# A change to a kernel

A Trainium2 kernel in raw Bass. Each change is traced through the code before it is run; then its result is given, and at the end why.

## The inputs

From the reference program:

~~~python
D_MODEL = 2048
BATCH = 1
SEQ = 256
DEPTH = 1
CHUNK = 64
D_MIX = D_MODEL
D_LRU = D_MIX // 2
D_POOL = D_MIX - D_LRU
LRU_HEADS = 16
LRU_HEAD_DIM = D_LRU // LRU_HEADS
CONV_WIDTH = 4
LRU_C = 8.0
POOL_WINDOWS = (2, 4, 8, 16)
POOL_GROUPS = len(POOL_WINDOWS)
POOL_GROUP_DIM = D_POOL // POOL_GROUPS
D_FF = ((8 * D_MODEL + 3 * 256 - 1) // (3 * 256)) * 256
N_MOD = 6
EPS = 1e-6
RET_HEADS = 4
RET_HEAD_DIM = 256
RET_WIDTH = RET_HEADS * RET_HEAD_DIM
RET_CHUNK = 128
RET_ROPE_THETA = 10000.0
MOBA_HEADS = 8
MOBA_HEAD_DIM = 128
MOBA_WIDTH = MOBA_HEADS * MOBA_HEAD_DIM
MOBA_BLOCK = 256
MOBA_TOPK = 3
MOBA_Q_CHUNK = 64
ROPE_THETA = 500000.0
ROT_DIM = MOBA_HEAD_DIM // 4
D_FF_2 = 5632
CONV_WIDTH_2 = 3
IN_SIZES = (RET_WIDTH, RET_WIDTH, RET_WIDTH, RET_WIDTH,
            MOBA_WIDTH, MOBA_WIDTH, MOBA_WIDTH,
            D_MODEL, D_MODEL)
IN_TOTAL = sum(IN_SIZES)
_drawn_inputs = setup_inputs
def setup_inputs(seed=0):
    out = dict(first_inputs(seed))
    for name, value in second_inputs(seed + 1).items():
        if name != "x":
            out[name + "_2"] = value
    return out
def setup_inputs(seed=0):
    import zlib
    import numpy as np
    out = dict(_drawn_inputs(seed))
    spreads = {}
    factors = {'g_norm_mix': 3.073,
     'b_conv': 3.804,
     'b_rg_a': 8.0,
     'b_rg_i': 8.0,
     'g_norm_ffn': 3.075,
     'ret_norm_w_2': 3.356,
     'conv_b_2': 8.0}
    for name, (base, spread) in spreads.items():
        noise = np.random.default_rng([zlib.crc32(name.encode()), seed]).standard_normal(out[name].shape)
        drawn = base * np.exp(spread * noise) if base else spread * noise
        out[name] = __import__('jax').numpy.asarray(drawn.astype(out[name].dtype))
    for name, factor in factors.items():
        out[name] = (out[name] * factor).astype(out[name].dtype)
    return out
~~~

## The kernel

This version passes the check below. Parts that the changes do not touch are left out, as marked.

~~~python
from contextlib import ExitStack
import concourse.bass as bass
import concourse.mybir as mybir
import numpy as np
F32 = mybir.dt.float32
F32R = mybir.dt.float32r
ACT = mybir.ActivationFunctionType
ALU = mybir.AluOpType
AX = mybir.AxisListType
P = 128
T = 256
D = 2048
DB = D // P
SLAB = 256
CHUNKS = 4
KT = DB // CHUNKS
RAW = 8
RING = 4
EPS = 1e-6
D_LRU = D // 2
LRU_HEAD = 64
LB = D_LRU // P
# ... lines 23 to 42 left out
PIECES = DB // 2
EARLY = 2
EARLY_RING = 4
LATE_RING = 2
HALF_SLABS = 8
HALF_CHUNKS = 2 * HALF_SLABS
TENSOR_PARTS = 8
OUT_ADDS = 2 * DB
OUT_ADD_RING, FFN_ADD_RING = 6, 4
def _early(G):
# ... lines 53 to 60 stand in the diff
ADD_AT = [50 + 26 * j // 32 for j in range(OUT_ADDS)] + [CHUNKS * 22 + j for j in range(2 * DB)]
LAST_ADD = {n: ADD_AT[DB * (n - TENSOR_PARTS) + DB - 1] for n in range(TENSOR_PARTS, ADA_PARTS)}
RIDE_SLABS = (LAST_ADD[ADA_PARTS - 1] + 3) // CHUNKS + 1
IN_ORDER = [*range(0, 4), *range(8, 12), *range(4, 8)]
IN2_ORDER = [*range(16, 28), *range(0, 16), *range(28, 44)]
V_SLABS = [*range(8, 12), *range(20, 24)]
PARAMS = {}
_at = 0
for _name, _rows in (
    ("c", DB), ("b_ada", N_MOD * DB), ("g_norm_mix", DB), ("w_conv", CONV * LB), ("b_conv", LB), ("b_rg_a", LB),
    ("b_rg_i", LB), ("lru_lambda", LB), ("ls_pool", LB), ("g_norm_ffn", DB), ("g_norm_final", DB),
    ("attn_norm_w_2", DB), ("ret_norm_w_2", LB), ("ffn_norm_w_2", DB), ("conv_w_2", CONV_2 * 2 * FB),
# ... lines 73 to 89 left out
def build(nc, dram, out):
    ctx = ExitStack()
    def at(name, shape, offset, dt=F32):
# ... lines 93 to 98 left out
    raw = at("raw", [P, RAW, KT, SLAB], place(RAW * KT * SLAB * 4))
    split = at("split", [P, RING, KT, 2, SLAB], place(RING * KT * 2 * SLAB * 4), F32R)
    H_AT = place(DB * 2 * T * 4)
    h_s = at("h_s", [P, DB, 2, T], H_AT, F32R)
    MID = place(DB * 2 * T * 4)
# ... lines 104 to 107 left out
    val4 = at("val4", [P, 4, T], val_at)
# ... lines 109 to 115 left out
    lam_e = at("lam_e", [P, LB], place(32))
    lam_z = at("lam_z", [P, LB], place(32))
    lam_q = at("lam_q", [P, LB], place(32))
    lam_p = at("lam_p", [P, LB], place(32))
    lam_8 = at("lam_8", [P, LB], place(32))
    lam_n8 = at("lam_n8", [P, LB], place(32))
# ... lines 122 to 131 left out
    F = place(0)
    mid_s = at("mid_s", [P, DB, 2, T], MID, F32R)
    rg_a = at("rg_a", [P, LB, P], MID)
    rg_i = at("rg_i", [P, LB, P], MID + 4096)
    a_sq = at("a_sq", [P, LB // 2, T], MID + 4096)
    gate_r = at("gate_r", [P, LB, T], MID + 16384)
    gate_i = at("gate_i", [P, LB, T], MID + 24576)
    qk_r = at("qk_r", [P, RET_HEADS, 2, 2, T], MID)
    o_r = at("o_r", [P, LB, 2, T], MID, F32R)
    v_r = at("v_r", [P, 2, 1024], MID + 16384)
    g_r = at("g_r", [P, LB, T], MID + 24576)
# ... lines 143 to 152 left out
    w_pool = at("w_pool_sb", [P, 4, 2, 256], MID + 8192)
    PAD = CONV - 1
    xr_pad = at("xr_pad", [P, LB, PAD + T], F + 28672)
    lru_t = at("lru_t", [P, LB, T], F + 28672)
    xc = at("xc", [P, LB, T], F + 36960)
# ... lines 158 to 186 left out
    def ada_place(piece):
        first_late = 4 * PIECES
        if piece < first_late:
            return piece % EARLY_RING, piece // EARLY_RING + 1, piece - EARLY_RING + 1
        slot, turn = (piece - first_late) % LATE_RING, (piece - first_late) // LATE_RING
        before = first_late // EARLY_RING
        last = piece - LATE_RING if turn else first_late - EARLY_RING + slot
        return slot, before + turn + 1, last + 1
    def add_slot(j):
        if j < OUT_ADDS:
            slot = j % OUT_ADD_RING
            return add_out[:, slot, :], slot, j // OUT_ADD_RING + 1
        slot = (j - OUT_ADDS) % FFN_ADD_RING
        return add_ffn[:, slot, :], slot, len(range(slot, OUT_ADDS, OUT_ADD_RING)) + (j - OUT_ADDS) // FFN_ADD_RING + 1
# ... lines 201 to 207 stand in the diff
    hi_ready = sem("hi_ready")
    lo_ready = sem("lo_ready")
    chunk_used = sem("chunk_used")
    low_copied = sem("low_copied")
    evacuated = sem("evacuated")
    params_loaded = sem("params_loaded")
    x_loaded = sem("x_loaded")
    side_loaded = sem("side_loaded")
    tables_loaded = sem("tables_loaded")
    ident_loaded = sem("ident_loaded")
    constants = sem("constants")
# ... lines 219 to 231 left out
    mod_ready = sem("mod_ready")
# ... lines 233 to 242 left out
    norm_t = sem("norm_t")
    norm_hi = sem("norm_hi")
    h_ready = sem("h_ready")
# ... lines 246 to 310 left out
    def tiles_of(S):
# ... lines 312 to 315 left out
        return KT
    block = ctx.enter_context(nc.Block())
    @block.sync
    def _(sp):
        sp.dma_start(par[:, :], dram["params"]).then_inc(params_loaded, 16)
        def load(pair, c, src, kt=KT):
            if not (isinstance(pair, int) and pair == 0):
                sp.wait_ge(lo_ready, 2 * CHUNKS * pair + c - RAW + 1)
            sp.dma_start(raw[:, c, 0:kt, :].rearrange("p k n -> p (k n)"), src).then_inc(raw_loaded[c], 16)
        def chunk(w, slab, c):
            return w[bass.ds(slab, 1), c].rearrange("a p n -> p (a n)")
        sp.dma_start(x_t[:, :, :], dram["x_fm"].rearrange("(b p) t -> p b t", p=P)).then_inc(x_loaded, 16)
        def load_ada(slot, n, i):
            part = ADA_ORDER[n]
            src = dram["w_ada"][2 * i * P:2 * i * P + 2 * P, part * ADA_COLS:(part + 1) * ADA_COLS]
            sp.dma_start(ada_slot(slot), src.rearrange("(k p) n -> p k n", p=P)).then_inc(ada_loaded[slot], 16)
        for piece in range(EARLY * PIECES):
# ... lines 333 to 345 stand in the diff
                    load_ada(slot, piece // PIECES, piece % PIECES)
            for j, at in enumerate(ADD_AT):
                if at == G - RAW:
                    where, slot, _ = add_slot(j)
                    if j == 0:
                        sp.wait_ge(chunk_used, CHUNKS * S_OUT)
                    elif j == OUT_ADDS:
                        sp.wait_ge(ada_multiplied, TENSOR_PARTS * PIECES)
                    if OUT_ADD_RING <= j < OUT_ADDS:
                        sp.wait_ge(ada_added, j - OUT_ADD_RING + 1)
                    elif j >= OUT_ADDS + FFN_ADD_RING:
                        sp.wait_ge(ada_added, j - FFN_ADD_RING + 1)
                    part, k = ADA_ORDER[TENSOR_PARTS + j // DB], j % DB
                    src = dram["w_ada"][k * P:(k + 1) * P, part * ADA_COLS:(part + 1) * ADA_COLS] if part < ADA_FIRST \
                        else dram["w_ada_late"][k * P:(k + 1) * P, part - ADA_FIRST]
                    sp.dma_start(where, src).then_inc(add_loaded[slot], 16)
            if G < 2 * HALF_CHUNKS:
                slab, c = _early(G)
                load(G // (2 * CHUNKS), G % (2 * CHUNKS), dram["w_in"][slab, c])
                continue
            S, c = G // CHUNKS, G % CHUNKS
            if S < S_OUT:
                src = dram["w_in"][S, c]
            elif S < S_FFN:
                src = dram["w_out"][S - S_OUT, c]
            else:
# ... lines 372 to 374 left out
                src = (dram["w_ffn_gate"], dram["w_ffn_up"])[s][i, c]
                c = G % CHUNKS
            load(S // 2, CHUNKS * (S % 2) + c, src)
        def stream_ffn(wa, wb, wd, first, done):
            for g, gu, n, down, kt, pairs in groups(first):
                with sp.Fori(done if g == 0 else 0, n) as i:
                    for c in range(2 * CHUNKS):
                        load(i + gu // 2, c, chunk((wa, wb)[c // CHUNKS], i + pairs, c % CHUNKS))
                with sp.Fori(0, OUT_SLABS // 2) as i:
                    for c in range(2 * CHUNKS):
                        load(i + down // 2, c, chunk(wd[g], i * 2 + c // CHUNKS, c % CHUNKS), kt)
        stream_ffn(dram["w_ffn_gate"], dram["w_ffn_up"], [dram[f"w_ffn_down{g}"] for g in range(3)], S_FFN,
                   done_pairs - S_FFN // 2)
        with sp.Fori(0, IN2_SLABS // 2) as i:
            for c in range(2 * CHUNKS):
                load(i + S_IN2 // 2, c, chunk(dram["w_in_2"], i * 2 + c // CHUNKS, c % CHUNKS))
        with sp.Fori(0, OUT_SLABS // 2) as i:
            for c in range(2 * CHUNKS):
                w = (dram["w_ret_up_2"], dram["w_moba_up_2"])[c // 2 % 2]
                load(i + S_MERGE // 2, c, chunk(w, i * 2 + c // CHUNKS, c % 2))
        with sp.Fori(0, OUT_SLABS // 2) as i:
            for c in range(2 * CHUNKS):
                load(i + S_OUT2 // 2, c, chunk(dram["w_out_2"], i * 2 + c // CHUNKS, c % CHUNKS))
        stream_ffn(dram["w_ffn_a_2"], dram["w_ffn_b_2"], [dram[f"w_ffn_down_2{g}"] for g in range(3)], S_FFN2, 0)
        for j, (at, n) in enumerate(OUT_BLOCKS):
            sp.wait_ge(out_ready, j + 1)
            sp.dma_start(out.rearrange("(b p) t -> p b t", p=P)[:, at:at + n, :], out_t[:, at:at + n, :])\
              .then_inc(stored, 16)
        sp.wait_ge(stored, 16 * len(OUT_BLOCKS))
    @block.gpsimd
    def _(pool):
        pool.memset(ones[:, :], 1.0).then_inc(constants, 1)
        pool.memset(rg_a[:, :, :], 0.0).then_inc(constants, 1)
        pool.memset(rg_i[:, :, :], 0.0).then_inc(constants, 1)
        pool.memset(xr_pad[:, :, 0:PAD], 0.0).then_inc(constants, 1)
        pool.memset(pool_x[:, :, :, 0:WPAD], 0.0).then_inc(constants, 1)
# ... lines 411 to 423 stand in the diff
        pool.dma_start(decay[:, :, :], dram["decay"]).then_inc(tables_loaded, 16)
        pool.dma_start(cmask[:, :], dram["cmask"]).then_inc(tables_loaded, 16)
        half = ROT // 2
        for j in range(8):
            pool.wait_ge(qkv_stored, j + 1)
            if j >= 1:
                pool.wait_ge(rotated, j)
            pair = qk_m[0:ROT, 2 * (j % 4):2 * (j % 4) + 2, j // 4, :]
            pool.dma_start(turned_m[0:half, :, :], pair[half:ROT]).then_inc(swapped, 16)
            pool.dma_start(turned_m[half:ROT, :, :], pair[0:half]).then_inc(swapped, 16)
    @block.tensor
    def _(pe):
        def slab(S, s, acts, kt=KT, guard=None, tok=False, rides=False, after=None):
            if not (isinstance(S, int) and S < 2):
                pe.wait_ge(evacuated, evac_count_of(S) - 1)
            for c in range(CHUNKS):
                if guard is not None:
                    guard(c)
                multiply(CHUNKS * S + c, c, s, acts, c * kt, kt, c == 0, c == CHUNKS - 1, tok)
# ... lines 443 to 446 left out
        def multiply(G, slot, s, acts, k0, kt, first, last, tok=False, ready=None):
            pe.wait_ge(lo_ready, G + 1)
            for k in range(kt):
                if ready is not None:
                    pe.wait_ge(h_ready, ready + k + 1)
                start, stop = first and k == 0, last and k == kt - 1
                for b in range(2):
                    if tok:
                        pe.matmul(ps[:, s, b, :], acts[:, k0 + k, 0, b * P:(b + 1) * P],
                                  split[:, slot, k, :, :].rearrange("p h n -> p (h n)"), start=start, stop=False)
                    else:
                        pe.matmul(ps[:, s, b, :], split[:, slot, k, 0, b * P:(b + 1) * P],
                                  acts[:, k0 + k, :, :].rearrange("p h t -> p (h t)"), start=start, stop=False)
                for b in range(2):
                    if tok:
                        mm = pe.matmul(ps[:, s, b, 0:SLAB], acts[:, k0 + k, 1, b * P:(b + 1) * P],
                                       split[:, slot, k, 0, :], start=False, stop=stop)
                    else:
                        mm = pe.matmul(ps[:, s, b, 0:T], split[:, slot, k, 1, b * P:(b + 1) * P],
                                       acts[:, k0 + k, 0, :], start=False, stop=stop)
            mm.then_inc(chunk_used, 1)
        offset = [HALF_SLABS]
        def evac_count_of(S):
            return S + offset[0]
        def multiply_ada(piece):
            n, i = piece // PIECES, piece % PIECES
            slot, times, _ = ada_place(piece)
            if i == 0 and n >= 2:
                pe.wait_ge(mod_ready, n - 1)
            pe.wait_ge(ada_loaded[slot], 16 * times)
            src = ada_slot(slot)
            for e in range(2):
                k = 2 * i + e
                for h in range(2):
                    g = 32 * (2 * h + e)
                    mm = pe.matmul(pm[2 + n % 2][g:g + 1, :], c_act[:, k:k + 1], src[:, e, 512 * h:512 * h + 512],
                                   start=(i == 0), stop=(i == PIECES - 1))
            mm.then_inc(ada_multiplied, 1)
        def turn_ada(n):
            pe.wait_ge(row_copied, n + 1)
            for j in range(4):
                mm = pe.matmul(pm[2 + n % 2][:, 2 * j:2 * j + 2], row[:, j * P:(j + 1) * P], sel[:, :],
                               start=True, stop=True)
            mm.then_inc(ada_turned, 1)
        def turn_sums(n):
            pe.wait_ge(ada_added, DB * (n - TENSOR_PARTS + 1))
            pe.wait_ge(mod_ready, n - 1)
            sums = ada_sums(n)
            for j in range(8):
                block = sums[:, j * P:(j + 1) * P] if ADA_ORDER[n] < ADA_FIRST else \
                    sums.rearrange("q (p j) -> q j p", j=8)[:, j, :]
                mm = pe.matmul(pm[2 + n % 2][:, j:j + 1], block, ones[:, 0:1], start=True, stop=True)
            mm.then_inc(ada_turned, 1)
        def ride_along(G):
            for r, at in enumerate(RIDE_AT):
# ... lines 502 to 508 stand in the diff
                    turn_sums(n)
        def sum_squares(n):
            pe.wait_ge(ssq_added, SSQ_BEFORE[n] + OUT_SLABS)
            if n == 2:
                pe.wait_ge(gf_added, OUT_SLABS)
                pe.matmul(pm[1][:, T:2 * T], ones[:, :], ssq_gf[:, 0, :], start=True, stop=False)
                pe.matmul(pm[1][:, T:2 * T], ones[:, :], ssq_gf[:, 1, :], start=False, stop=True)
            pe.matmul(pm[1][:, 0:T], ones[:, :], ssq[:, 0, :], start=True, stop=False)
            pe.matmul(pm[1][:, 0:T], ones[:, :], ssq[:, 1, :], start=False, stop=True).then_inc(ssq_summed, 1)
        def closing(S, s, acts, kt, n, turn):
            pe.wait_ge(evacuated, evac_count_of(S) - 1)
            for c in range(CHUNKS):
                G = CHUNKS * S + c
# ... lines 522 to 533 left out
                mm.then_inc(chunk_used, 1)
# ... lines 535 to 552 left out
        def normed(k, n=None):
            def guard(c):
                if n is not None and c == 2:
                    sum_squares(n)
                pe.wait_ge(h_ready, DB * k + KT * (c + 1))
            return guard
        pe.wait_ge(constants, 1)
        pe.wait_ge(c_ready, 1)
        pe.wait_ge(rows_ready, 7)
        for piece in range(EARLY * PIECES):
            multiply_ada(piece)
            if piece == 4:
                sum_squares(0)
            if piece % PIECES == PIECES - 1:
                turn_ada(piece // PIECES)
        def gates(q):
            pe.wait_ge(conv_ready, q + 1)
            if q == 0:
                pe.wait_ge(side_loaded, 16 * 5)
            if q >= 1:
                pe.wait_ge(gates_read, q)
            for b in range(2):
                blk = 2 * q + b
                pe.matmul(pm[b][:, 0:T], rg_a[:, blk, :], xc[:, blk, :], start=True, stop=True)
                mm = pe.matmul(pm[b][:, T:2 * T], rg_i[:, blk, :], xc[:, blk, :], start=True, stop=True)
            mm.then_inc(gates_mm, 1)
        def pool_product(g):
            pe.wait_ge(pooled, g + 1)
            if g == 0:
                pe.wait_ge(gates_read, 4)
            else:
                pe.wait_ge(pool_ready, g)
            for b in range(2):
                for k in range(2):
                    mm = pe.matmul(pm[0][:, b * T:(b + 1) * T], w_pool[:, g, k, b * P:(b + 1) * P],
                                   pool_x[:, g, k, WPAD:], start=(k == 0), stop=(k == 1))
            mm.then_inc(pool_mm, 1)
        def half_slab(E, after=None):
            if E >= 2:
# ... lines 592 to 604 stand in the diff
            else:
                slab(S_IN + q, q % 2, h_s, rides=True)
            if 1 <= q <= 4:
                gates(q - 1)
            if q == 6:
                pool_product(0)
            if 8 <= q <= 10:
                pool_product(q - 7)
        def mixed(c):
            pe.wait_ge(pool_ready if c < 2 else y_ready, 2 * (c % 2 + 1))
        for q in range(OUT_SLABS - 1):
            slab(S_OUT + q, q % 2, mid_s, guard=mixed if q == 0 else None, rides=True)
        closing(S_OUT + OUT_SLABS - 1, 1, mid_s, KT, 1, 0)
        def first_pair(gu):
            for i in range(2 * CHUNKS):
# ... lines 620 to 622 left out
                multiply(G, G % RING, s, h_s, c * KT, KT, c == 0, c == CHUNKS - 1,
                         ready=DB + c * KT if s == 0 else None)
        def ffn(first, k_h, n_sq, h_s, mid_s, n_in=None):
            for g, gu, n, down, kt, pairs in groups(first):
                done = 0
                if g == 0:
# ... lines 629 to 631 left out
                    for i in range(first == S_FFN, done):
                        for s in range(2):
                            slab(gu + 2 * i + s, s, h_s, guard=normed(k_h, n_in) if i + s == 0 else None,
                                 rides=first == S_FFN)
                with pe.Fori(done, n) as i:
                    slab(i * 2 + gu, 0, h_s)
                    slab(i * 2 + gu + 1, 1, h_s)
                def hidden(c):
                    pe.wait_ge(mid_ready, (first == S_FFN2) * (FB // 2) + pairs + -(-kt * (c + 1) // 2))
                slab(down, 0, mid_s, kt, guard=hidden)
                slab(down + 1, 1, mid_s, kt)
                ends = first == S_FFN2 and g == len(FFN_GROUPS) - 1
                with pe.Fori(1, OUT_SLABS // 2 - ends) as i:
                    slab(i * 2 + down, 0, mid_s, kt)
                    slab(i * 2 + down + 1, 1, mid_s, kt)
                if ends:
                    slab(down + OUT_SLABS - 2, 0, mid_s, kt)
                    closing(down + OUT_SLABS - 1, 1, mid_s, kt, n_sq, 1)
        ffn(S_FFN, 1, 2, h_s, mid_s)
# ... lines 651 to 700 left out
        for q in range(IN2_SLABS):
            slab(S_IN2 + q, q % 2, h_s, guard=normed(2) if q == 0 else None, tok=q in V_SLABS,
# ... lines 703 to 723 left out
        with pe.Fori(0, OUT_SLABS) as m:
            for s, acts in ((0, o_r), (1, o_m)):
                pe.wait_ge(evacuated, m * 2 + HALF_SLABS + S_MERGE + s - 1)
                for c in range(2):
                    multiply(m * CHUNKS + CHUNKS * S_MERGE + 2 * s + c, 2 * s + c, s, acts, c * KT, KT, c == 0, c == 1)
        offset[0] = HALF_SLABS + OUT_SLABS
        def merged(c):
            pe.wait_ge(merged_ready, 2 * (c + 1))
        for q in range(2):
            slab(S_OUT2 + q, q, h_s, guard=merged if q == 0 else None)
        with pe.Fori(1, OUT_SLABS // 2) as i:
            slab(i * 2 + S_OUT2, 0, h_s)
            slab(i * 2 + S_OUT2 + 1, 1, h_s)
        ffn(S_FFN2, 3, 4, mid_s, h_s, n_in=3)
    @block.scalar
    def _(act):
        def convert(pair, s, c, kt=KT):
            G = 2 * CHUNKS * pair + CHUNKS * s + c
            act.wait_ge(raw_loaded[CHUNKS * s + c], 16 * (pair + 1))
            if not (isinstance(pair, int) and G < RING):
                act.wait_ge(chunk_used, G - RING + 1)
            act.activation(split[:, c, 0:kt, 0, :], raw[:, CHUNKS * s + c, 0:kt, :], ACT.Copy).then_inc(hi_ready, 1)
        def copy_low(E, s, used):
            act.wait_ge(chunk_used, used)
            if not (isinstance(E, int) and E < 2):
                act.wait_ge(evacuated, E - 1)
            act.activation(low[:, s, :, :], ps[:, s, :, T:2 * T], ACT.Copy).then_inc(low_copied, 1)
        offset = [HALF_SLABS]
        def turn(pair, s, mid=None, kt_next=KT, closes=False):
            for c in range(CHUNKS):
                if s == 0:
                    convert(pair, 1, c, kt_next)
                elif not (closes and c == CHUNKS - 1):
                    convert(pair + 1, 0, c, kt_next)
                if mid is not None:
                    mid(c)
            S = 2 * pair + s
            if not closes:
                copy_low(S + offset[0], s, CHUNKS * S + CHUNKS)
        def copy_row(n):
            act.wait_ge(ada_multiplied, PIECES * (n + 1))
            if n >= 1:
                act.wait_ge(ada_turned, n)
            act.activation(row[:, :], pm[2 + n % 2][:, :], ACT.Copy).then_inc(row_copied, 1)
        def copy_rides(G):
            for n, at in LAST_RIDE.items():
                if at + 1 == G and n != 3:
                    copy_row(n)
# ... lines 772 to 795 left out
        def norm_block(k, shift, b):
            act.wait_ge(norm_t, DB * k + b + 1)
            act.activation(h_s[:, b, 0, :], scaled(k, b), ACT.Identity,
                           bias=mod[:, shift * DB + b:shift * DB + b + 1]).then_inc(norm_hi, 1)
        def norm(k, shift):
            for b in range(DB):
                norm_block(k, shift, b)
        act.wait_ge(params_loaded, 16)
        act.activation(c_act[:, :], col("c", 0, DB), ACT.Silu).then_inc(c_ready, 1)
        act.wait_ge(x_loaded, 16)
        for j in range(OUT_SLABS):
            if j >= 2:
                act.wait_ge(ssq_added, j - 1)
            act.activation(val[:, j % 2, :, :], x_t[:, 2 * j:2 * j + 2, :], ACT.Square).then_inc(squared, 1)
        root(0)
# ... lines 811 to 838 stand in the diff
                blk = 2 * q + b
                act.activation(gate_r[:, blk, :], pm[b][:, 0:T], ACT.Sigmoid, bias=col("b_rg_a", blk))
                last = act.activation(gate_i[:, blk, :], pm[b][:, T:2 * T], ACT.Sigmoid, bias=col("b_rg_i", blk))
            last.then_inc(gates_read, 1)
        def lru_decay(half):
            if half == 0:
                act.wait_ge(lam_ready, 1)
                act.wait_ge(gates_read, 4)
                act.wait_ge(conv_ready, 4)
            for blk in range(4 * half, 4 * half + 4):
# ... lines 849 to 852 left out
        def first_mid(q):
            def mid(c):
                if q >= HALF_SLABS:
# ... lines 856 to 872 left out
        def gelu(j):
            act.wait_ge(evacuated, HALF_SLABS + 8 + j + 1)
            act.activation(val[:, j % 2, :, :], val[:, j % 2, :, :], ACT.Gelu_apprx_tanh).then_inc(gelu_ready, 1)
        def y_high(j):
            act.wait_ge(y_full, j + 1)
            act.activation(mid_s[:, LB + 2 * j:LB + 2 * j + 2, 0, :], xc[:, 2 * j:2 * j + 2, :], ACT.Copy).then_inc(y_hi, 1)
# ... lines 879 to 886 left out
        for q in range(IN_SLABS):
            if q < HALF_SLABS:
                half_turn(HALF_SLABS + q, first_mid(q))
# ... lines 890 to 901 left out
        convert(S_FFN // 2, 0, CHUNKS - 1)
        norm(1, 3)
        def ffn(first, n_sq, pre=None):
            for g, gu, n, down, kt, pairs in groups(first):
                def hidden_pair(i, kt_next=KT, mid=None):
                    pair = i + gu // 2
                    def up_mid(c):
                        if c == 0 and first == S_FFN:
                            act.wait_ge(evacuated, pair * 2 + (HALF_SLABS + 1))
# ... lines 911 to 919 left out
                if first == S_FFN and g == 0:
                    done = (RIDE_SLABS + 2 - S_FFN) // 2
                    for i in range(2 * CHUNKS):
                        ahead = CHUNKS * S_FFN + i + RING
                        convert(ahead // (2 * CHUNKS), ahead // CHUNKS % 2, ahead % CHUNKS)
                        if i == 2 * CHUNKS - 2:
                            copy_low(gu + offset[0], 0, CHUNKS * gu + 2 * CHUNKS - 1)
                    act.wait_ge(evacuated, gu + HALF_SLABS + 1)
# ... lines 928 to 931 left out
                elif g == 0:
                    done = 1
                    hidden_pair(0, mid=lambda slab, c: root(3) if (slab, c) == (0, 2) else None)
# ... lines 935 to 958 left out
        ffn(S_FFN, 2, (2, h_s, gain))
# ... lines 960 to 1000 left out
        for q in range(IN2_SLABS):
# ... lines 1002 to 1006 left out
            if q >= 28:
                k = q - 28
                sg, j = (sig_r, k) if k < 8 else (sig_m, k - 8)
                act.wait_ge(evacuated, HALF_SLABS + S_IN2 + q + 1)
                act.activation(sg[:, 2 * j:2 * j + 2, :], val[:, q % 2, :, :], ACT.Sigmoid).then_inc(act_done, 1)
        for m in range(OUT_SLABS):
            pair, s = (S_MERGE + m) // 2, m % 2
            for c in range(CHUNKS):
                if s == 0:
                    convert(pair, 1, c)
                else:
                    convert(pair + 1, 0, c)
                if c == 1:
                    copy_low(HALF_SLABS + S_MERGE + 2 * m, 0, CHUNKS * (S_MERGE + m) + 2)
            copy_low(HALF_SLABS + S_MERGE + 2 * m + 1, 1, CHUNKS * (S_MERGE + m) + 4)
            act.wait_ge(merged_t, m + 1)
            act.activation(h_s[:, 2 * m:2 * m + 2, 0, :], val[:, 0, :, :], ACT.Copy).then_inc(merged_hi, 1)
        offset[0] = HALF_SLABS + OUT_SLABS
# ... lines 1025 to 1030 left out
    def _(dve):
# ... lines 1032 to 1035 left out
        def convert(pair, s, c, kt=KT):
            G = 2 * CHUNKS * pair + CHUNKS * s + c
            dve.wait_ge(hi_ready, G + 1)
            dve.tensor_tensor(split[:, c, 0:kt, 1, :], raw[:, CHUNKS * s + c, 0:kt, :],
                              split[:, c, 0:kt, 0, :].bitcast(F32), ALU.subtract).then_inc(lo_ready, 1)
        unsplit = [0]
        def evacuate(E, s, dst, scale=None, plus=None):
            dve.wait_ge(low_copied, E + 1 - unsplit[0])
# ... lines 1044 to 1057 left out
            dve.wait_ge(evacuated, E + 1)
        offset = [HALF_SLABS]
        def turn(pair, s, dst, mid=None, kt_next=KT, scale=None):
            for c in range(CHUNKS):
                if s == 0:
                    convert(pair, 1, c, kt_next)
                else:
                    convert(pair + 1, 0, c, kt_next)
# ... lines 1066 to 1068 left out
        def finish_ada(n):
            part = ADA_ORDER[n]
            dve.wait_ge(ada_turned, n + 1)
            dve.tensor_tensor(mod[:, part * 8:part * 8 + 8].rearrange("p (h j) -> p h j", h=2),
                              pm[2 + n % 2][:, 0:8].rearrange("p (j h) -> p h j", h=2),
                              col("b_ada", part * 8, 8).rearrange("p (h j) -> p h j", h=2), ALU.add).then_inc(mod_ready, 1)
        def add_rides(G):
            for j, at in enumerate(ADD_AT):
                if at == G:
                    k, sums = j % DB, ada_sums(TENSOR_PARTS + j // DB)
                    piece, slot, times = add_slot(j)
                    dve.wait_ge(add_loaded[slot], 16 * times)
                    if k == 0:
                        dve.tensor_scalar(sums, piece, c_act[:, k:k + 1], None, ALU.mult).then_inc(ada_added, 1)
                    else:
                        dve.wait_ge(ada_added, j)
                        dve.scalar_tensor_tensor(out=sums, in0=piece, scalar=c_act[:, k:k + 1], in1=sums,
                                                 op0=ALU.mult, op1=ALU.add).then_inc(ada_added, 1)
            for n, at in LAST_ADD.items():
                if at + 3 == G:
                    part = ADA_ORDER[n]
                    dve.wait_ge(ada_turned, n + 1)
                    dve.tensor_tensor(mod[:, part * 8:part * 8 + 8], pm[2 + n % 2][:, 0:8], col("b_ada", part * 8, 8), ALU.add)\
                       .then_inc(mod_ready, 1)
        def finish_rides(G):
            for n, at in LAST_RIDE.items():
                if at + 3 == G and n != 3:
                    finish_ada(n)
# ... lines 1097 to 1104 left out
        def closing_residual(n, s, gate, turn):
            for b in range(2):
                if b == 0:
                    dve.wait_ge(half_done, turn + 1)
                else:
                    dve.wait_ge(chunk_used, CHUNKS * (S_OUT + OUT_SLABS if n == 1 else S_END))
# ... lines 1111 to 1133 left out
            var = dve.tensor_scalar(rstd[:, :], pm[1][:, 0:T], 1.0 / D, EPS, ALU.mult, ALU.add)
            if n == 2:
                own(dve.tensor_scalar(rstd_h[:, :], pm[1][:, T:2 * T], 1.0 / D, None, ALU.mult))
                var = dve.scalar_tensor_tensor(out=rstd_h[:, :], in0=rstd[:, :], scalar=EPS, in1=rstd_h[:, :],
                                               op0=ALU.mult, op1=ALU.add)
            var.then_inc(var_ready, 1)
        def inverse(n):
            dve.wait_ge(std_ready, n + 1)
            own(dve.reciprocal(rstd[:, :], rstd[:, :]))
        def inv_rms(n):
            variance(n)
            inverse(n)
        def norm_scaled(k, b):
            if b >= 4 and not (k == 0 and b >= LB):
                dve.wait_ge(h_ready, DB * k + b - 3)
            return dve.scalar_tensor_tensor(out=scaled(k, b), in0=x_t[:, b, :], scalar=gain[:, b:b + 1],
                                            in1=rstd[:, :] if k == 0 else pm[1][:, T:2 * T], op0=ALU.mult, op1=ALU.mult)
        def norm_low(k, shift, b):
            dve.wait_ge(norm_hi, DB * k + b + 1)
            dve.scalar_tensor_tensor(out=h_s[:, b, 1, :], in0=scaled(k, b),
                                     scalar=mod[:, shift * DB + b:shift * DB + b + 1],
                                     in1=h_s[:, b, 0, :].bitcast(F32), op0=ALU.add, op1=ALU.subtract).then_inc(h_ready, 1)
        def norm(k, shift, blocks, after=lambda b: None):
            for b in blocks:
                norm_scaled(k, b).then_inc(norm_t, 1)
                if b > blocks[0]:
                    norm_low(k, shift, b - 1)
                    after(b - 1)
            norm_low(k, shift, blocks[-1])
            after(blocks[-1])
            dve.wait_ge(h_ready, DB * k + blocks[-1] + 1)
# ... lines 1165 to 1185 left out
        lam = col("lru_lambda", 0, LB)
# ... lines 1187 to 1194 left out
        for n in (15, 13, 11, 9, 7, 5, 3):
            own(dve.scalar_tensor_tensor(out=lam_p[:, :], in0=lam_p[:, :], scalar=1.0 / n, in1=lam_q[:, :],
                                         op0=ALU.add, op1=ALU.mult))
        own(dve.scalar_tensor_tensor(out=lam_p[:, :], in0=lam_p[:, :], scalar=1.0, in1=lam_z[:, :],
                                     op0=ALU.add, op1=ALU.mult))
        own(dve.tensor_scalar(lam_e[:, :], lam, 0.0, None, ALU.min))
        own(dve.scalar_tensor_tensor(out=lam_z[:, :], in0=lam_p[:, :], scalar=-2.0, in1=lam_e[:, :],
                                     op0=ALU.mult, op1=ALU.add))
        own(dve.tensor_scalar(lam_8[:, :], lam_z[:, :], LRU_C, None, ALU.mult))
        dve.tensor_scalar(lam_n8[:, :], lam_z[:, :], -LRU_C, None, ALU.mult).then_inc(lam_ready, 1)
# ... lines 1205 to 1213 stand in the diff
            ahead = 2 * E + c + RING
# ... lines 1215 to 1241 stand in the diff
            for j in range(CONV):
                tap = CONV - 1 - j
                for b in range(2):
                    blk = 2 * q + b
                    src = xr_pad[:, blk, tap:tap + T]
                    w = col("w_conv", tap * LB + blk)
                    if j == 0:
                        ins = dve.tensor_scalar(xc[:, blk, :], src, w, col("b_conv", blk), ALU.mult, ALU.add)
                    else:
                        ins = dve.scalar_tensor_tensor(out=xc[:, blk, :], in0=src, scalar=w, in1=xc[:, blk, :],
# ... lines 1252 to 1263 left out
        def input_gate(half):
            r = slice(4 * half, 4 * half + 4)
            own(dve.tensor_tensor(gate_i[:, r, :], gate_i[:, r, :], xc[:, r, :], ALU.mult))
        def recurrence(half):
# ... lines 1268 to 1270 left out
            for blk in range(4 * half, 4 * half + 4):
                ins = dve.tensor_tensor_scan(out=xc[:, blk, :], data0=gate_r[:, blk, :], data1=gate_i[:, blk, :],
                                             initial=0.0, op0=ALU.mult, op1=ALU.add)
            own(ins)
        def gated(j):
            dve.wait_ge(gelu_ready, j + 1)
            dve.tensor_tensor(xc[:, 2 * j:2 * j + 2, :], xc[:, 2 * j:2 * j + 2, :], val[:, j % 2, :, :], ALU.mult)\
               .then_inc(y_full, 1)
        def y_low(j):
            dve.wait_ge(y_hi, j + 1)
            dve.tensor_tensor(mid_s[:, LB + 2 * j:LB + 2 * j + 2, 1, :], xc[:, 2 * j:2 * j + 2, :],
                              mid_s[:, LB + 2 * j:LB + 2 * j + 2, 0, :].bitcast(F32), ALU.subtract).then_inc(y_ready, 1)
# ... lines 1283 to 1307 left out
        def first_mid(q):
            def mid(c):
                if q >= HALF_SLABS:
# ... lines 1311 to 1326 left out
        for q in range(IN_SLABS):
            if q < HALF_SLABS:
                E, mid = HALF_SLABS + q, first_mid(q)
                for c in range(2):
                    half_converts(E, c)
                    mid(c)
                evacuate(E, E % 2, partial(q), plus=partial(q))
# ... lines 1334 to 1340 left out
        def pre_low(pre, j):
            k_h, dst, gains = pre
            for b in range(2 * j, 2 * j + 2):
                dve.wait_ge(norm_hi, DB * k_h + b + 1)
                dve.scalar_tensor_tensor(out=dst[:, b, 1, :], in0=x_t[:, b, :], scalar=gains[:, b:b + 1],
                                         in1=dst[:, b, 0, :].bitcast(F32), op0=ALU.mult, op1=ALU.subtract).then_inc(h_ready, 1)
# ... lines 1347 to 1357 left out
        def residual_turn(S, k, gate, n_norm, pair, s, kt_next=KT, mid=None, last=False, pre=None):
# ... lines 1359 to 1373 left out
            if n_norm in (1, 4) and k == OUT_SLABS - 1:
                if last:
                    both(1)
                else:
                    for c in range(CHUNKS):
                        if c < CHUNKS - 1:
                            convert(pair + 1, 0, c, kt_next)
# ... lines 1381 to 1399 left out
        dve.wait_ge(mod_ready, 6)
# ... lines 1401 to 1403 left out
        dve.wait_ge(mod_ready, 10)
        modulated_gain(4, "g_norm_ffn", 0, DB)
        closing_rms(1, 0, lambda: convert(S_FFN // 2, 0, CHUNKS - 1))
        norm(1, 3, range(DB))
# ... lines 1408 to 1424 left out
        def ffn(first, n_sq, gate, mid_s=mid_s, pre=None):
            scale = rstd if first == S_FFN2 else None
            for g, gu, n, down, kt, pairs in groups(first):
                h0 = (first == S_FFN2) * (FB // 2) + pairs
                def hidden_pair(i, kt_next=KT, mid=None):
# ... lines 1430 to 1453 left out
                if first == S_FFN and g == 0:
                    done = (RIDE_SLABS + 2 - S_FFN) // 2
                    for i in range(2 * CHUNKS):
                        ahead = CHUNKS * S_FFN + i + RING
                        convert(ahead // (2 * CHUNKS), ahead // CHUNKS % 2, ahead % CHUNKS)
# ... lines 1459 to 1461 left out
                    for i in range(1, done):
                        def mid(slab, c):
                            finish_rides(CHUNKS * (S_FFN + slab) + c)
# ... lines 1465 to 1479 left out
                if g == 0 and gate is not None:
                    dve.wait_ge(mod_ready, ADA_PARTS)
# ... lines 1482 to 1494 left out
                else:
                    for q in range(OUT_SLABS):
                        end = down + q + 1 == S_END
                        residual_turn(down + q, q, gate, n_sq, (down + q) // 2, q % 2,
                                      kt_next=kt if q < OUT_SLABS - 1 else KT, last=end, pre=pre)
        own(dve.tensor_tensor(gain[:, :], col("g_norm_final", 0, DB), col("attn_norm_w_2", 0, DB), ALU.mult))
        ffn(S_FFN, 2, 5, pre=(2, h_s, gain))
# ... lines 1502 to 1623 left out
        for m in range(OUT_SLABS):
            pair, s = (S_MERGE + m) // 2, m % 2
            for c in range(CHUNKS):
                if s == 0:
                    convert(pair, 1, c)
                else:
                    convert(pair + 1, 0, c)
                if c == 1:
# ... lines 1632 to 1635 left out
                    evacuate(HALF_SLABS + S_MERGE + 2 * m, 0, val[:, 0, :, :])
                    own(dve.tensor_tensor(val[:, 0, :, :], val[:, 0, :, :], sig_r[:, 2 * m:2 * m + 2, :], ALU.mult))
            evacuate(HALF_SLABS + S_MERGE + 2 * m + 1, 1, val[:, 1, :, :])
# ... lines 1639 to 1641 left out
            dve.tensor_tensor(h_s[:, 2 * m:2 * m + 2, 1, :], val[:, 0, :, :],
                              h_s[:, 2 * m:2 * m + 2, 0, :].bitcast(F32), ALU.subtract).then_inc(merged_ready, 1)
        offset[0] = HALF_SLABS + OUT_SLABS
# ... lines 1645 to 1648 left out
        ffn(S_FFN2, 4, None, mid_s=h_s)
        closing_rms(4, 1, lambda: own(gained(OUT_SLABS - 1)))
        for at, n in OUT_BLOCKS:
# ... lines 1652 to 1654 left out
def chunked(w, kt=KT, order=None):
# ... lines 1656 to 1679 left out
def laid_out(inputs):
# ... lines 1681 to 1689 left out
    d["w_in"] = chunked(a["w_in"][0], order=IN_ORDER)
    d["w_out"] = chunked(np.concatenate([a["w_out"][0][D_LRU:], a["w_out"][0][:D_LRU]]))
    d["w_rg_a"] = np.ascontiguousarray(a["w_rg_a"][0].reshape(LB, 2, LRU_HEAD, LRU_HEAD).transpose(1, 0, 2, 3))
    d["w_rg_i"] = np.ascontiguousarray(a["w_rg_i"][0].reshape(LB, 2, LRU_HEAD, LRU_HEAD).transpose(1, 0, 2, 3))
    d["w_pool"] = a["w_pool"][0]
# ... lines 1695 to 1703 left out
        at = 0
# ... lines 1705 to 1708 left out
def kernel(**inputs):
# ... lines 1710 to 1713 left out
    dram = {k[3:]: nc.dram_tensor(k, v.shape, F32, kind="ExternalInput").ap() for k, v in arrays.items()}
    out = nc.dram_tensor("out_fm", (D, T), F32, kind="ExternalOutput").ap()
    build(nc, dram, out)
    r = _run(nc, [arrays], core_ids=[0])
    return np.ascontiguousarray(np.asarray(r.results[0]["out_fm"]).T)[None]
~~~

## The check

Each version is built for the chip and then run in the instruction-level simulator with its race detector on. The run must end, and the outputs must be finite and agree with the reference within bounds. A version can fail by a data race, a semaphore race, a deadlock, NaN or inf, wrong values, a read of memory that it has not written, or a refusal by the build. The simulator fills memory that was never written with NaN and refuses most reads of bytes that still belong to an earlier tile.

## Change 1, to the kernel above

~~~diff
--- before.py
+++ after.py
@@ -53,8 +53,8 @@
     half, r = divmod(G, HALF_CHUNKS)
     return r // 2, 2 * half + r % 2
 def _rides():
-    at = list(range(HALF_CHUNKS))
-    at += [HALF_CHUNKS + r + r // 4 for r in range((TENSOR_PARTS - 4) * PIECES)]
+    at = [1, 1, 3, 3, 5, 5, 6, 6, 8, 8, 10, 10, 12, 12, 13, 13]
+    at += [HALF_CHUNKS + (r | 1) + r // 4 for r in range((TENSOR_PARTS - 4) * PIECES)]
     return at
 RIDE_AT = _rides()
 LAST_RIDE = {n: RIDE_AT[PIECES * (n - EARLY) + PIECES - 1] for n in range(EARLY, TENSOR_PARTS)}
@@ -201,7 +201,7 @@
     def ada_sums(n):
         return (acc_out if n < 10 else acc_ffn)[:, n % 2, :]
     def scaled(k, b):
-        return xc[:, b - LB, :] if k == 0 and b >= LB else val4[:, b % 4, :]
+        return xc[:, b % LB, :] if k == 0 else val4[:, b % 4, :]
     def sem(name):
         return ctx.enter_context(nc.semaphore(name))
     raw_loaded = [sem(f"raw_loaded{k}") for k in range(RAW)]
@@ -333,13 +333,12 @@
             if piece >= EARLY_RING:
                 sp.wait_ge(ada_multiplied, piece - EARLY_RING + 1)
             load_ada(piece % EARLY_RING, piece // PIECES, piece % PIECES)
-        for G in range(RAW):
-            slab, c = _early(G)
-            load(0, G, dram["w_in"][slab, c])
+            if piece in (10, 12):
+                load(0, piece // 2 - 5, dram["w_in"][0, piece // 2 - 5])
         done_pairs = -(-(RIDE_SLABS * CHUNKS + RAW) // (2 * CHUNKS))
-        for G in range(RAW, done_pairs * 2 * CHUNKS):
+        for G in range(2, done_pairs * 2 * CHUNKS):
             for r, at in enumerate(RIDE_AT):
-                if at == G - RAW:
+                if at + min(RAW, 3 + at // 2) == G:
                     piece = EARLY * PIECES + r
                     slot, _, free = ada_place(piece)
                     sp.wait_ge(ada_multiplied, free)
@@ -411,13 +410,15 @@
         pool.memset(pool_a[:, :, 0:WPAD], 0.0).then_inc(constants, 1)
         for n in range(16):
             pool.memset(inv_n[:, n:n + 1], 1.0 / (n + 1)).then_inc(constants, 1)
+        pool.wait_ge(constants, 3)
+        pool.wait_ge(chunk_used, 4)
         pool.dma_start(ident[:, :], dram["ident"]).then_inc(ident_loaded, 16)
-        pool.dma_start(w_pool[:, :, :, :], dram["w_pool"].rearrange("g (k p) n -> p g k n", p=P)).then_inc(side_loaded, 16)
-        pool.wait_ge(constants, 3)
         for w, sb in ((dram["w_rg_a"], rg_a), (dram["w_rg_i"], rg_i)):
             for k in range(2):
                 pool.dma_start(sb[64 * k:64 * k + 64, :, 64 * k:64 * k + 64], w[k].rearrange("h i j -> i h j"))\
                     .then_inc(side_loaded, 16)
+        pool.wait_ge(chunk_used, HALF_CHUNKS)
+        pool.dma_start(w_pool[:, :, :, :], dram["w_pool"].rearrange("g (k p) n -> p g k n", p=P)).then_inc(side_loaded, 16)
         pool.wait_ge(chunk_used, CHUNKS * S_FFN)
         pool.dma_start(rope_r[:, :, :], dram["rope_r"]).then_inc(tables_loaded, 16)
         pool.dma_start(rope_m[:, :, :], dram["rope_m"]).then_inc(tables_loaded, 16)
@@ -502,7 +503,7 @@
                 if at == G:
                     multiply_ada(EARLY * PIECES + r)
             for n, at in LAST_RIDE.items():
-                if at + 2 == G and n != 3:
+                if at + (1 if n == 3 else 2) == G:
                     turn_ada(n)
             for n, at in LAST_ADD.items():
                 if at + 2 == G:
@@ -592,13 +593,11 @@
                 pe.wait_ge(evacuated, E - 1)
             for c in range(2):
                 k0 = KT * (2 * (E // HALF_SLABS) + c)
-                if E % HALF_SLABS == 0:
-                    pe.wait_ge(h_ready, k0 + KT)
-                multiply(2 * E + c, (2 * E + c) % RING, E % 2, h_s, k0, KT, c == 0, c == 1)
+                multiply(2 * E + c, (2 * E + c) % RING, E % 2, h_s, k0, KT, c == 0, c == 1,
+                         ready=k0 if E % HALF_SLABS == 0 else None)
                 ride_along(2 * E + c)
         for E in range(HALF_SLABS):
             half_slab(E)
-        turn_ada(3)
         for q in range(IN_SLABS):
             if q < HALF_SLABS:
                 half_slab(HALF_SLABS + q)
@@ -811,28 +810,30 @@
         act.wait_ge(lam_abs, 1)
         act.activation(lam_e[:, :], lam_p[:, :], ACT.Exp, scale=-1.0).then_inc(lam_exp, 1)
         copy_row(0)
+        for c in range(2):
+            convert(0, 0, c)
         copy_row(1)
+        act.wait_ge(mod_ready, 2)
         for b in range(LB):
             norm_block(0, 0, b)
-            if b in (3, 5, 7):
-                convert(0, 0, (b - 3) // 2)
-        convert(0, 0, 3)
+            if b in (5, 7):
+                convert(0, 0, (b - 1) // 2)
         def half_turn(E, mid=None):
             for c in range(2):
                 G = 2 * E + c
                 ahead = G + RING
                 convert(ahead // (2 * CHUNKS), ahead // CHUNKS % 2, ahead % CHUNKS)
                 copy_rides(G)
+                if G == LAST_RIDE[3] + 1:
+                    copy_row(3)
+                    act.wait_ge(mod_ready, 4)
+                    for b in range(LB, DB):
+                        norm_block(0, 0, b)
                 if mid is not None:
                     mid(c)
-            if E == HALF_SLABS - 1:
-                copy_row(3)
             copy_low(E, E % 2, 2 * E + 2)
         for E in range(HALF_SLABS):
             half_turn(E)
-        act.wait_ge(mod_ready, 4)
-        for b in range(LB, DB):
-            norm_block(0, 0, b)
         def sigmoids(q):
             act.wait_ge(gates_mm, q + 1)
             for b in range(2):
@@ -1205,9 +1206,6 @@
         def modulated_gain(scale, name, first, n):
             own(dve.scalar_tensor_tensor(out=gain[:, first:first + n], in0=mod[:, scale * DB + first:scale * DB + first + n],
                                          scalar=1.0, in1=col(name, first, n), op0=ALU.add, op1=ALU.mult))
-        def first_converts(b):
-            if b in (3, 5, 7):
-                convert(0, 0, (b - 3) // 2)
         def partial(q):
             return xr_pad[:, 2 * q:2 * q + 2, PAD:] if q < 4 else pool_x[:, q - 4, :, WPAD:]
         def half_converts(E, c):
@@ -1215,27 +1213,36 @@
             convert(ahead // (2 * CHUNKS), ahead // CHUNKS % 2, ahead % CHUNKS)
             finish_rides(2 * E + c)
         finish_ada(0)
+        dve.wait_ge(mod_ready, 1)
+        modulated_gain(1, "g_norm_mix", 0, LB)
+        for b in range(LB):
+            norm_scaled(0, b).then_inc(norm_t, 1)
+        for c in range(2):
+            convert(0, 0, c)
         finish_ada(1)
         dve.wait_ge(mod_ready, 2)
-        modulated_gain(1, "g_norm_mix", 0, LB)
-        norm(0, 0, range(LB), first_converts)
-        convert(0, 0, 3)
+        for b in range(LB):
+            norm_low(0, 0, b)
+            if b in (5, 7):
+                convert(0, 0, (b - 1) // 2)
+        dve.wait_ge(h_ready, LB)
         dve.wait_ge(constants, 22)
         for E in range(HALF_SLABS):
             for c in range(2):
                 half_converts(E, c)
-                if (E, c) == (5, 0):
+                G = 2 * E + c
+                if G == LAST_RIDE[2] + 3:
                     dve.wait_ge(mod_ready, 3)
                     modulated_gain(1, "g_norm_mix", LB, LB)
-                if (E, c) >= (6, 0):
-                    for b in range(LB + 2 * (2 * E + c - 12), LB + 2 * (2 * E + c - 12) + 2):
+                if 10 <= G < 14:
+                    for b in range(LB + 2 * (G - 10), LB + 2 * (G - 10) + 2):
                         norm_scaled(0, b).then_inc(norm_t, 1)
-            if E == HALF_SLABS - 1:
-                finish_ada(3)
-                dve.wait_ge(mod_ready, 4)
+                if G == LAST_RIDE[3] + 1:
+                    finish_ada(3)
+                    dve.wait_ge(mod_ready, 4)
+                    for b in range(LB, DB):
+                        norm_low(0, 0, b)
             evacuate(E, E % 2, partial(E))
-        for b in range(LB, DB):
-            norm_low(0, 0, b)
         dve.wait_ge(h_ready, DB)
         own(dve.memset(pool_b[:, :, 0:WPAD], 0.0))
         def conv(q):
~~~

### Trace

1. Hunks in order.
- `_rides`: changes RIDE_AT, hence LAST_RIDE for n = 2 and 3 and many of the ride triggers.
- `scaled`: for k == 0 every block now goes to `xc[:, b % LB, :]` instead of val4 for b < LB.
- sync queue: raw chunks 0 and 1 load inside the early ada loop; the main loop starts at G = 2; ride pieces are issued at G = at + min(RAW, 3 + at // 2).
- gpsimd queue: `ident`, rg_a and rg_i loads now wait for `constants` 3 and `chunk_used` 4; the w_pool load moves behind `chunk_used` 16.
- `ride_along`: turn_ada(3) runs at LAST_RIDE[3] + 1.
- `half_slab`: per-block h_ready waits; the standalone turn_ada(3) goes.
- scalar queue: converts 0 and 1 sit between copy_row(0) and copy_row(1); a new `mod_ready` 2 wait; copy_row(3) and the second-half norm blocks move into half_turn's chunk loop.
- vector queue: gain after finish_ada(0); all eight norm_scaled first, then converts, finish_ada(1), then all eight norm_low; the second half is re-timed.

2. Ride numbers. PIECES = 8, TENSOR_PARTS = 8, so RIDE_AT has 16 + 32 entries. The later ones are r = 0, 1 -> 17, r = 2, 3 -> 19, a middle pair r = 14, 15 -> 34, and the last pair r = 30, 31 -> 54. LAST_RIDE is {2: 6, 3: 13, 4: 24, 5: 34, 6: 44, 7: 54}. The vector test `G == LAST_RIDE[2] + 3` fires at G = 9, just before the `10 <= G < 14` blocks, which give b = 8, 9 up to 14, 15. All eight late blocks are covered, before G = 14, where finish_ada(3) runs.

3. Sync queue. Is every raw chunk loaded once, from the right source? Piece 10 gives `10 // 2 - 5` = 0, and piece 12 gives 1. `_early(0)` is (0, 0) and `_early(1)` is (0, 1), matching `dram["w_in"][0, ...]`. The loop then starts at G = 2 with `load(G // 8, G % 8, ...)`. No chunk is skipped or repeated. Ride issue points: at = 1 -> G 4, 3 -> 7, 5 -> 10, 6 -> 12, 8 -> 15, 10 -> 18, 12 -> 20, 13 -> 21, 17 -> 25, 54 -> 62. All are at least 2, so none is lost. Piece 16 waits for `ada_multiplied` 13, which the PE early loop reaches by itself. This closes.

4. Can the early part of the scalar queue stall? After copy_row(0) it runs convert(0, 0, 0), which needs raw_loaded[0] = 16. Sync issues that after piece 10, whose wait is `ada_multiplied` >= 7, and the PE reaches 7 before turn_ada(0). convert(0, 0, 1) needs piece 12, whose wait is 9. That requires the PE past turn_ada(0), whose row_copied 1 comes from copy_row(0), earlier on the scalar queue. Both converts have G < RING and no `chunk_used` wait. Then copy_row(1) needs `ada_multiplied` 16 and `ada_turned` 1, both reachable. Then comes the new `act.wait_ge(mod_ready, 2)`, which needs the vector queue to execute finish_ada(1).

5. Vector queue, new head, in program order:
- finish_ada(0): waits for `ada_turned` 1, increments mod_ready to 1.
- `dve.wait_ge(mod_ready, 1)`, then `modulated_gain(1, "g_norm_mix", 0, LB)`, which reads mod columns 16 to 23. Whether ADA_ORDER[0] is part 2 is in left-out lines; old uses of mod_ready 2 show only that parts 0 and 2 are the first two.
- `for b in range(LB): norm_scaled(0, b).then_inc(norm_t, 1)`, with LB = 1024 // 128 = 8.

Does norm_scaled itself wait on anything? Its body, which no hunk changes, begins
`if b >= 4 and not (k == 0 and b >= LB): dve.wait_ge(h_ready, DB * k + b - 3)`.
For k = 0:
- b = 0 to 3: no wait; four writes to xc[:, 0..3, :], norm_t becomes 4.
- b = 4: `b >= 4` is true and `b >= LB` is false, so the wait is h_ready >= 0 + 4 - 3 = 1.
- b = 7 would wait for h_ready >= 4.

That guard matched the ring of four in val4. The hunk at `scaled` moved the data to eight places in xc, but the guard in norm_scaled remains.

6. Who can raise h_ready to 1? The printed increments are in norm_low (`.then_inc(h_ready, 1)`) and pre_low. Both are vector instructions. pre_low belongs to later phases. The first norm_low(0, 0, 0) stands in the loop `for b in range(LB): norm_low(0, 0, b)`, placed after this loop, after `convert(0, 0, c)` and after finish_ada(1), on the same queue. Could some left-out line before this point raise h_ready? The PE waits for exactly `ready + k + 1` blocks, k = 0 giving 1, and the vector queue waits for `h_ready, LB` after eight norm_lows. An earlier increment would let the PE read an h_s block before norm_low wrote it, so the count leaves no room for one.

7. Did the old order meet this guard? In `norm`, norm_scaled(b) is followed by norm_low(b - 1). Before norm_scaled(0, 4) the queue had already run norm_low for b = 0, 1 and 2, so h_ready reaches 3 and 1 is met. At b = 7, norm_low 0 to 5 have gone and 4 is met. The change took away that interleaving and left the waits. The late loop, b = 8 to 15, is exempt through `b >= LB`; the first half is not.

8. Does any other engine release it? With the vector queue held at norm_scaled(0, 4):
- scalar: stopped at mod_ready 2, since finish_ada(1) is behind the held wait; it therefore issues no norm_block.
- tensor: can finish pieces 0 to 15 and turn_ada(1), then `pe.wait_ge(lo_ready, 1)` in multiply never passes, since the vector convert(0, 0, 0) is also behind the wait.
- sync: issues up to G = 7, then at G = 8 waits for lo_ready >= 8 + 0 - 8 + 1 = 1.
- gpsimd: waits for `chunk_used` 4, which comes only from the PE.

Nothing here increments h_ready. The Trainium skill's architecture page says each engine has its own instruction stream and that the engines synchronize only through semaphores, and its hang page names an unsatisfiable set of semaphore waits as a usual cause of a kernel hang. This is that shape: a queue waits for a count that only its own later instruction raises.

9. Remaining places, briefly.
- Could an earlier race be met? xc blocks 0 to 3 are written earlier than before. The old code wrote xc at E >= 6, while ride pieces were still cycling through the early ring. What else occupied those bytes at the start is in left-out lines; no printed line shows a conflict.
- gpsimd: the wait for `chunk_used` 4 needs no ident or gate load on the printed PE path up to four chunks, and gates still wait for side_loaded 16 * 5. pool_product(0) runs at q = 6 behind gates, so moving w_pool after chunk 16 is covered.
- PE `ready=k0`: with k0 = 0 and KT = 4 the waits are 1 to 4, and for the second chunk 5 to 8, which norm_low would supply if reached.
- turn_ada(3) at G = 14: PE issues it after the multiply of chunk 14, and scalar copy_row(3) sits at its own G = 14 after convert of chunk 18, whose `chunk_used` need is 15, which the PE raises before turning. This closes.

10. Weighing. The self-wait at norm_scaled(0, 4) holds on every schedule and comes before any half slab is multiplied. The unseen order of ADA_ORDER is only a possibility. The forecast is a hang: the vector queue stops at `dve.wait_ge(h_ready, 1)`, and the other queues come to rest behind it.

Verdict before the run: it deadlocks (chance of passing: 3 in 100).

### Result

The version deadlocked.

~~~text
DeadlockException: Deadlock detected!
simulate(): machine quiescent with 12 timeline(s) still parked — deadlock:
  Core 0: DVE waits for an instruction of its own.
  The program has branches, so an instruction said to be still to come may never run.
  Core 0: DVE is stuck at I-14447 (TensorScalarPtr, kernel.py:1150): h_ready (Sem153) is 0 and must be >= 1. DVE I-14462 (TensorScalarPtr, kernel.py:1154) would add 1, but comes 8 instructions after this wait, on the same engine; 63 more instructions would add to it.
  Core 0: SP is stuck at I-170 (DMACopy, kernel.py:324): lo_ready (Sem109) is 0 and must be >= 1. DVE I-14455 (TensorTensor, kernel.py:1040) would add 1, but comes 4 instructions after I-14447, where DVE is stuck; 567 more instructions would add to it.
  Core 0: ACT is stuck at I-11256 (EventSemaphore, just before kernel.py:797): mod_ready (Sem140) is 1 and must be >= 2
~~~

## Trying a fix

Steps 5 and 6 found this fault: DVE I-14447 is norm_scaled(0, 4), held for h_ready >= 1, and I-14462 is the later norm_low that would add it. With eight places in xc, k == 0 needs no ring guard; the late half is covered by the wait for LB.

~~~diff
--- before.py
+++ after.py
@@ -1146,5 +1146,5 @@
             inverse(n)
         def norm_scaled(k, b):
-            if b >= 4 and not (k == 0 and b >= LB):
+            if b >= 4 and k != 0:
                 dve.wait_ge(h_ready, DB * k + b - 3)
             return dve.scalar_tensor_tensor(out=scaled(k, b), in0=x_t[:, b, :], scalar=gain[:, b:b + 1],
~~~

Blocks 0 to 7 now write eight distinct places without waiting. Blocks 8 to 15 reuse them only after h_ready 8, which follows both reads of each place. Later norms keep their guard for val4. The re-timed rides, turn_ada(3) at chunk 14 and its norms close by count. What remains is a second fault hidden behind the first: the order in ADA_ORDER, likely part 2 first, or shared bytes in left-out lines. Chance of passing: 82 in 100.

The patched version passed the check.

The run confirms that the build and check accept the patched version, which was not run on a chip. The patch cures the fault: it removes a wait that protected nothing at k == 0 and adds no order. It gives up no overlap and no part of the change. The printed code shows no other place to mend. The forecast's doubt over `ADA_ORDER` and shared bytes was a guess at left-out lines, and the check raised no objection.

## Why change 1 failed

An in-order queue cannot pass a wait whose count needs an increment from its own later instruction. The rule comes from the code and the message. Before the change, `norm` interleaved `norm_low(b - 1)` with `norm_scaled(b)`, so h_ready had three increments ahead of b = 4. The Trainium skill's hang page lists unsatisfiable semaphore waits as a cause, so a chip would hang too (not run).

The trace in hindsight. The forecast was right, and steps 5 and 6 decided it. The message confirms step 8 for SP at lo_ready 1 and ACT at mod_ready 2; its printed lines name neither the tensor nor the gpsimd queue. Step 6's claim that no unseen line raises h_ready earlier was inferred, and the printed 0 settles it. The open doubts over `ADA_ORDER` in step 5 and the bytes under `xc` in step 9 rested on left-out lines; the patched version keeps both, and the check raised no objection to either.

To carry over. When a change splits an interleaved produce-and-consume loop into two loops on one queue, or moves its buffer to a larger ring, recompute the slot-reuse wait inside each unchanged helper and check that the increments it needs from its own queue still precede it, and that those it needs from other queues do not depend on its passing.
